# A change to a kernel

A Trainium2 kernel in Tile. Each change is traced through the code before it is run; then its result is given, and at the end why.

## The inputs

From the reference program:

~~~python
D_MODEL = 1024
BATCH = 1
SEQ = 512
DEPTH = 2
N_META = 16
CHUNK = 64
PAD = CHUNK - N_META
D_FF = 2816
EPS = 1e-6
N_MIXERS = 2
N_RET = (DEPTH + 1) // 2
N_GLA = DEPTH // 2
RET_HEADS = 4
RET_DK = D_MODEL // RET_HEADS
RET_DV = 2 * D_MODEL // RET_HEADS
RET_IN = 2 * D_MODEL + 4 * D_MODEL
ROPE_BASE = 10000.0
GLA_HEADS = 4
GLA_DK = D_MODEL // 2 // GLA_HEADS
GLA_DV = D_MODEL // GLA_HEADS
GLA_RANK = 16
GLA_TAU = 16.0
GLA_HK = GLA_HEADS * GLA_DK
GLA_HV = GLA_HEADS * GLA_DV
GLA_IN = 2 * GLA_HK + 2 * GLA_HV + GLA_RANK
kernel_name = "hybrid_retnet_gla_macaron_meta"
_drawn_inputs = setup_inputs
def setup_inputs(seed: int = 0) -> dict:
    key = jax.random.key(seed)
    ks = jax.random.split(key, 20)
    nrm = lambda k, shape, fan_in: jax.random.normal(k, shape, jnp.float32) * (fan_in ** -0.5)
    gain = lambda k, shape: 1.0 + 0.01 * jax.random.normal(k, shape, jnp.float32)
    return {
        "x": jax.random.normal(ks[0], (BATCH, SEQ, D_MODEL), jnp.float32),
        "meta_tokens": jax.random.normal(ks[1], (N_META, D_MODEL), jnp.float32),
        "norm_ffn1": gain(ks[2], (DEPTH, D_MODEL)),
        "ffn1_w_in": nrm(ks[3], (DEPTH, D_MODEL, 2 * D_FF), D_MODEL),
        "ffn1_w_out": nrm(ks[4], (DEPTH, D_FF, D_MODEL), D_FF),
        "norm_mix": gain(ks[5], (DEPTH, D_MODEL)),
        "norm_ffn2": gain(ks[6], (DEPTH, D_MODEL)),
        "ffn2_w_in": nrm(ks[7], (DEPTH, D_MODEL, 2 * D_FF), D_MODEL),
        "ffn2_w_out": nrm(ks[8], (DEPTH, D_FF, D_MODEL), D_FF),
        "ret_w_in": nrm(ks[9], (N_RET, D_MODEL, RET_IN), D_MODEL),
        "ret_head_norm": gain(ks[10], (N_RET, RET_HEADS, RET_DV)),
        "ret_w_out": nrm(ks[11], (N_RET, RET_HEADS * RET_DV, D_MODEL), RET_HEADS * RET_DV),
        "gla_w_in": nrm(ks[12], (N_GLA, D_MODEL, GLA_IN), D_MODEL),
        "gla_w_gate": nrm(ks[13], (N_GLA, GLA_RANK, GLA_HK), GLA_RANK),
        "gla_b_gate": 0.1 * jax.random.normal(ks[14], (N_GLA, GLA_HK), jnp.float32),
        "gla_head_norm": gain(ks[15], (N_GLA, GLA_HEADS, GLA_DV)),
        "gla_w_out": nrm(ks[16], (N_GLA, GLA_HV, D_MODEL), GLA_HV),
        "final_norm": gain(ks[17], (D_MODEL,)),
    }
def setup_inputs(seed=0):
    import zlib
    import numpy as np
    out = dict(_drawn_inputs(seed))
    spreads = {}
    factors = {'norm_ffn1': 6.463,
     'norm_mix': 3.266,
     'norm_ffn2': 26.076,
     'ret_head_norm': 31.301,
     'gla_b_gate': 3.061,
     'gla_head_norm': 64.0,
     'final_norm': 32.907}
    for name, (base, spread) in spreads.items():
        noise = np.random.default_rng([zlib.crc32(name.encode()), seed]).standard_normal(out[name].shape)
        drawn = base * np.exp(spread * noise) if base else spread * noise
        out[name] = __import__('jax').numpy.asarray(drawn.astype(out[name].dtype))
    for name, factor in factors.items():
        out[name] = (out[name] * factor).astype(out[name].dtype)
    return out
~~~

## The kernel

This version passes the check below. Parts that the changes do not touch are left out, as marked.

~~~python
import collections
from contextlib import ExitStack
import numpy as np
import concourse.bass as bass
import concourse.tile as tile
from concourse import mybir
from concourse._compat import with_exitstack
F32 = mybir.dt.float32
F32R = mybir.dt.float32r
I32 = mybir.dt.int32
AF = mybir.ActivationFunctionType
ALU = mybir.AluOpType
P = 128
HP = P // 2
D = 1024
KD = D // P
NM = 16
MR = 32
T = 528
EPS = 1e-6
NF = 22
# ... lines 22 to 42 left out
class Weights:
# ... lines 44 to 47 left out
    def __init__(self, tc, ctx, raw_bufs=7, pair_bufs=3, bufs=7):
        self.nc, self.tc = tc.nc, tc
        self.behind = None
        self.raw_pool = ctx.enter_context(tc.tile_pool(name="wraw", bufs=raw_bufs))
        self.pair_pool = ctx.enter_context(tc.tile_pool(name="wpair", bufs=pair_bufs))
        self.pool = ctx.enter_context(tc.tile_pool(name="wsplit", bufs=bufs))
# ... lines 54 to 60 left out
        self.split = self.taken = self.keys = 0
    def add(self, key, ap):
        c = self.keys
        self.keys += 1
        for o in range(0, ap.shape[1], PW):
            part = ap[:, o:o + PW]
            self.loads["raw"].append(((c, o), len(self.plan), (part,)))
            self.plan.append((key, c, o, part.shape[1], None))
    def add_unit(self, key, ap1, ap2, order, parted=False):
# ... lines 70 to 73 left out
        self.loads["pair"].append((c, len(self.plan), (a["a11"], a["a22"], a["a21"]), parted))
        for q in ("a11", "a12", "a22"):
            self.loads["raw"].append(((c, q), len(self.plan), (a[q],)))
        for q in order:
            self.plan.append((key + (q,), c, q, n, order))
    def _load(self):
        nc = self.nc
        for kind, loads in self.loads.items():
            while self.begun[kind] < min(self.over[kind] + self.room[kind], len(loads)):
                c, first, aps, *parted = loads[self.begun[kind]]
                if kind == "pair" and first > self.split + 3 * len(self.UNIT):
# ... lines 85 to 87 left out
                    t = self.pair_pool.tile([P, 2, PW], F32, tag="pair", name=f"pair{c}")[:, :, :n]
# ... lines 89 to 100 left out
    def _split(self, upto):
        V = self.nc.vector
        while self.split < min(upto, len(self.plan)):
            i = self.split
# ... lines 105 to 117 left out
            hi = home[0].tile([P, PW], F32R, tag="hi", name=f"whi{i}")
            lo = home[0].tile([P, PW], F32R, tag="lo", name=f"wlo{i}")
            with ExitStack() as order_:
                if self.behind and i < self.FRONT:
                    for ins in self.behind:
                        order_.enter_context(self.tc.issue_after(ins.ins))
                self.nc.scalar.copy(hi[:, :n], raw)
                V.tensor_sub(lo[:, :n], raw, hi[:, :n].bitcast(F32))
            self.parts[i] = (hi, lo)
            self.split += 1
# ... lines 128 to 143 left out
    def get(self, key):
# ... lines 145 to 151 left out
        assert self.split >= i + n
        return [(j,) + self.parts.pop(j) for j in range(i, i + n)]
    @staticmethod
    def at(w, c):
        _, hi, lo = w[c // PW]
# ... lines 157 to 163 left out
    def more(self, pool, n, ahead):
        self.homes.append((pool, n, set()))
# ... lines 166 to 171 left out
def trunk(ctx, tc, a):
    nc = tc.nc
    V, S, G = nc.vector, nc.scalar, nc.gpsimd
    const = ctx.enter_context(tc.tile_pool(name="const", bufs=1))
    resid = ctx.enter_context(tc.tile_pool(name="resid", bufs=1))
    upool = ctx.enter_context(tc.tile_pool(name="upool", bufs=1))
    tmp = ctx.enter_context(tc.tile_pool(name="tmp", bufs=2))
    acc = ctx.enter_context(tc.tile_pool(name="acc", bufs=2, space=bass.MemoryType.PSUM))
    W = Weights(tc, ctx)
    def ffn_steps(last, late):
# ... lines 182 to 185 left out
        groups = LAST_GROUPS if last else GROUPS
        for gi, (f0, f1) in enumerate(groups):
            for f in range(max(f0, NPL), f1, 2):
                steps.append(("i", "g", f))
                steps += outs
                outs = []
                steps.append(("i", "u", f))
            plain = last and gi == len(groups) - 1
            outs = [("l" if plain else "o", gi, d) for d in range(0, KD, 1 if plain else 2)]
        return steps + outs
    def plan_ffn(w_in, w_out, layer, which, last=False, late=False):
        first = True
        for kind, a_, b_ in ffn_steps(last, late):
# ... lines 199 to 208 left out
            elif kind == "i":
                W.add_unit(key, w_in[layer, o], w_in[layer, o + 1], W.FIRST if first else W.UNIT,
                           last and b_ == LAST_GROUPS[1][0])
                first = False
            else:
                f0, f1 = (LAST_GROUPS if last else GROUPS)[a_]
                c = slice(f0 * P, f1 * P)
                if kind == "o":
                    W.add_unit(key, w_out[layer, b_, :, c], w_out[layer, b_ + 1, :, c], W.UNIT, last and a_ == 0)
# ... lines 218 to 276 left out
        return resid.tile([P, 2, T], F32, tag=f"x{k}", name=f"x{k}")
# ... lines 278 to 296 left out
    idle = acc.tile([P, 2, 512], F32, tag="acc", name="idle")[:, 0, :].rearrange("p (n c) -> p n c", c=P)
# ... lines 298 to 302 left out
    S.activation(ngains, gains, AF.Copy, scale=-1.0)
# ... lines 304 to 309 left out
        return tc.high_priority(offset=HEAD_START)
    count = [0]
    pend = collections.deque()
    def later(n, fn):
        pend.append([n, fn])
# ... lines 315 to 328 left out
    def psum_pool(banks):
        count[0] += 1
        other["banks"], other["turn"], other["ring"] = banks, 0, None
        return tc.tile_pool(name=f"psum{count[0]}", bufs=1, space=bass.MemoryType.PSUM)
# ... lines 333 to 336 left out
        return acc.tile([P, 2, 512], F32, tag="acc", name=name)
# ... lines 338 to 348 left out
    def split(hi, lo, src):
        S.copy(hi, src)
        V.tensor_sub(lo, src, hi.bitcast(F32))
    def rsqrt_rows(sq, parts, width, name, finish):
# ... lines 353 to 360 left out
        ms = tmp.tile([P, 8], F32, tag="ms", name=f"ms_{name}")
        V.tensor_scalar(ms[:w, :nj], st[:w, :nj], 1.0 / width, EPS, ALU.mult, ALU.add)
        r = tmp.tile([P, 8], F32, tag="r", name=f"r_{name}")
        G.tensor_tensor(r[:w, :nj], ms[:w, :nj], half_neg[:w, :nj], ALU.pow)
        dg = tmp.tile([P, T], F32, tag="hf", name=f"dg_{name}")
# ... lines 366 to 368 left out
        def spread(q):
            bc = bank(f"bc_{name}{q}")
            nc.tensor.matmul(bc[:, :np_], lhsT=ones[:w, :], rhs=dg[:w, q * np_:(q + 1) * np_], start=True, stop=True)
            finish(bc, q)
        return [lambda q=q: spread(q) for q in range(parts)]
    def enter(gcol, by, lag=1, lag2=1):
# ... lines 375 to 377 left out
        sq = tmp.tile([P, T], F32, tag="sqa", name=f"sqa_{name}", bufs=1)
# ... lines 379 to 387 left out
        def squared(d, ahead=False):
            if d == 0:
                S.activation(sq[:, t0:], x[0][:, t0:], AF.Square)
            else:
                t = tmp.tile([P, T], F32, tag="hf" if ahead and d in (1, 5) else "sg", name=f"sq_{name}_{d}")
                act = S.activation(t[:, t0:], x[d][:, t0:], AF.Square)
                if ahead and d == 1:
                    odd.append(t)
                    return
                o = odd[0] if ahead and d % 2 else sq
                last = act, V.tensor_add(o[:, t0:], o[:, t0:], t[:, t0:])
                if ahead and d == KD - 1:
                    last = act, V.tensor_add(sq[:, t0:], sq[:, t0:], o[:, t0:])
# ... lines 401 to 405 left out
            return last if d else None
        def feed(d, ins):
# ... lines 408 to 410 left out
            if d == KD - 1:
                with tc.issue_after(ins.ins):
# ... lines 413 to 416 left out
        def stats():
# ... lines 418 to 420 left out
            for b0, w, nb, _ in by:
# ... lines 422 to 426 left out
                cols.append(col)
                col += nb
            dg = tmp.tile([P, T], F32, tag="hf", name=f"dg_{name}")
            for (b0, w, nb, m), c in zip(by, cols):
                ms = tmp.tile([P, 8], F32, tag="ms", name=f"ms_{name}{c}")
# ... lines 432 to 435 left out
                ins = V.tensor_tensor(dg[:w, b0:b0 + m].rearrange("p (j t) -> p j t", j=nb),
                                      ident[:w, :n].unsqueeze(1).broadcast_to([w, nb, n]),
                                      r.unsqueeze(2).broadcast_to([w, nb, n]), ALU.mult)
            W.behind = (ins,)
            def spread():
                for b0, w, nb, m in by:
                    bc = bank(f"bc_{name}_{b0}")
                    nc.tensor.matmul(bc[:, :m], lhsT=ones[:w, :], rhs=dg[:w, b0:b0 + m], start=True, stop=True)
                    S.copy(rb[:, b0:b0 + m], bc[:, :m])
# ... lines 445 to 448 left out
        S.activation(hi, src, AF.Copy, scale=by_row)
# ... lines 450 to 460 left out
    def u_sums(pool, name, halves, normed, hi, lo):
# ... lines 462 to 466 left out
        split(hi[:, :, :wd], lo[:, :, :wd], t)
# ... lines 468 to 470 left out
    def unit_steps(key, name, order, halves, nk, rhs, places, row1, c22, c21, behind=None):
        started, hold = set(), {}
        first = order == W.FIRST
        def step(q):
# ... lines 475 to 480 left out
            for k in range(nk):
                with tc.issue_after(behind.ins) if behind else ExitStack():
# ... lines 483 to 487 left out
            with urgent():
                if q == "s1":
                    S.copy(s_[:, 0], to["Z"])
                elif q == "a11":
                    S.copy(ab[:, int(first)], X)
                    if first:
                        V.tensor_sub(ab[:, 0], ab[:, 1], s_[:, 1])
                elif q == "s2":
                    S.copy(s_[:, 1] if first else ab[:, 1], X)
# ... lines 497 to 503 left out
    def unit(key, name, order, halves, nk, rhs, pool, row1, c22, c21, behind=None):
# ... lines 505 to 510 left out
        for st in unit_steps(key, name, order, halves, nk, rhs, places, row1, c22, c21, behind):
# ... lines 512 to 522 left out
    def ffn(which, layer, halves, gcol, feed, late=False):
# ... lines 524 to 526 left out
        with tc.tile_pool(name=f"h_{me}", bufs=4) as hp, tc.tile_pool(name=f"t_{me}", bufs=1) as tp, \
                tc.tile_pool(name=f"u_{me}", bufs=3) as up_, psum_pool(4) as pp:
# ... lines 529 to 551 left out
            def renorm():
                for h, r0, r1 in ((0, a0, a1), (1, a0, a1), (1, b0, b1)):
                    for j in range(2):
                        k = 4 * h + 2 * j
                        split(uha[:, k:k + 2, r0:r1], ula[:, k:k + 2, r0:r1], normed[j][:, :, 1 - h, r0:r1])
            def gates(f):
                return [tmp.tile([P, T], F32, tag="sg", name=f"g{me}{f + i}") for i in range(2)]
# ... lines 559 to 563 left out
            def hidden(f, y, part=None):
                gi = [g[0] <= f < g[1] for g in groups].index(True)
                if feed is None and gi == len(groups) - 1:
                    h = hp.tile([P, 2, 2, T], F32R, tag="H", name=f"h{me}{f}")
                    for i in range(2):
                        split(pair(h[:, 0, i, :], halves), pair(h[:, 1, i, :], halves), y[:, 2 - 2 * i:4 - 2 * i])
                elif part == 1:
                    h, t = halfway.pop()
                    hi, lo = h[:, 0, :, :wd], h[:, 1, :, :wd]
                    with urgent():
                        split(hi[:, :2], lo[:, :2], y[:, :2])
                    V.tensor_sub(t[:, 0], y[:, 1], y[:, 3])
                    split(hi[:, 3], lo[:, 3], t[:, 0])
                    t_sums(t, None, None, y[:, 0])
                    split(hi[:, 6], lo[:, 6], t[:, 3])
                else:
# ... lines 580 to 582 left out
                    if part is None:
                        t_sums(t, y[:, 1:3], y[:, 3], y[:, 0])
                        split(hi[:, :3], lo[:, :3], y[:, :3])
                        split(hi[:, 3:], lo[:, 3:], t)
                    else:
                        with urgent():
                            split(hi[:, 2], lo[:, 2], y[:, 2])
                            V.tensor_sub(t[:, 1], y[:, 2], y[:, 3])
                            split(hi[:, 4], lo[:, 4], t[:, 1])
                            V.scalar_tensor_tensor(t[:, 2], y[:, 1], -1.0, t[:, 1], ALU.mult, ALU.subtract)
                            split(hi[:, 5], lo[:, 5], t[:, 2])
                        halfway.append((h, t))
# ... lines 595 to 598 left out
            def evac(f, outs):
                sg = tmp.tile([P, T], F32, tag="sg", name=f"sg{me}{f}")
# ... lines 601 to 606 left out
                up = tmp.tile([P, T], F32, tag="hf", name=f"hf{me}{f}")
# ... lines 608 to 615 left out
                if f % 2:
                    todo.append((f - 1, y))
# ... lines 618 to 640 left out
            def plain_first():
                ps, out = zip(*[halves_of(f"p{me}{s}0") for s in "gu"])
                for q in range(2):
                    ws = [W.get((which, layer, "p", s, 0, q)) for s in "gu"]
                    for k in range(KD // 2 * q, KD // 2 * (q + 1)):
                        for i in range(2):
                            with tc.issue_after(ins.ins) if k == 0 and i == 1 else ExitStack():
                                for hf, (r0, r1) in enumerate(halves):
                                    ins = mm3(ps[i][hf], *W.at(ws[i], k % (KD // 2) * P), uh[k][:, r0:r1],
# ... lines 650 to 653 left out
                return dict(zip("gu", out))
# ... lines 655 to 669 left out
            def unit_u(f, g, first):
                y = []
                last = feed and f + 2 == NF
                def row1(ab, qz):
# ... lines 674 to 676 left out
                    if last:
                        hidden(f, y[0], 0)
                def c22(c, s):
                    y.append(gated(f))
# ... lines 681 to 683 left out
                def c21(c):
                    V.scalar_tensor_tensor(y[0][:, 0], c, -1.0, g[1][:, a0:a1], ALU.mult, ALU.mult)
                    if last:
# ... lines 687 to 689 left out
                if f < NPL:
                    todo.append((f, y[0]))
                elif not last:
                    hidden(f, y[0])
            def unit_o(gi, d, behind):
# ... lines 695 to 698 left out
                def row1(ab, qz):
                    o = pair(x[d], halves)
                    V.scalar_tensor_tensor(o, ab, -0.5, o, ALU.mult, ALU.add)
                    ins = V.scalar_tensor_tensor(o, qz, -0.5, o, ALU.mult, ALU.add)
                    if feed and gi == len(groups) - 1:
                        feed(d, ins)
# ... lines 705 to 708 left out
                def c21(c):
                    o = x[d + 1][:, a0:a1]
                    ins = V.scalar_tensor_tensor(o, c, 0.5, o, ALU.mult, ALU.add)
                    if feed and gi == len(groups) - 1:
                        feed(d + 1, ins)
                unit((which, layer, "o", gi, d), f"{me}o{gi}{d}", W.UNIT, halves, len(hs), rhs, up_, row1, c22, c21, behind)
            first, outs, g = True, {}, []
            steps = ffn_steps(feed is None, late)
            for n, (kind, a_, b_) in enumerate(steps):
                if kind == "p":
# ... lines 719 to 736 left out
                    elif not late and f >= NPL - 2:
                        g.append(evac(f, outs))
# ... lines 739 to 758 left out
    def out_steps(name, key, hh, hl, halves, scale, feed, per=1, part=None):
# ... lines 760 to 774 left out
        def step(d):
# ... lines 776 to 780 left out
            with urgent():
                ins = V.scalar_tensor_tensor(xv, ps[d][:, :len(halves), :wd], scale, xv, ALU.mult, ALU.add)
            if feed:
                feed(d, ins)
# ... lines 785 to 788 left out
    def out_last(key, hh, hl, halves, scale):
# ... lines 790 to 795 left out
        def evac(d, hf):
# ... lines 797 to 800 left out
            else:
                t = tmp.tile([P, T], F32, tag="hf", name=f"sqf{hf}_{d}")
# ... lines 803 to 810 left out
        def first_half(bc, _):
            r0, r1 = halves[0]
            for q in range(4):
                y = tail_[:, 2 + q, :2 * wd]
                for i in range(2):
                    d = 2 * q + i
                    V.scalar_tensor_tensor(y[:, i * wd:(i + 1) * wd], x[d][:, r0:r1], gains[:, G_FIN + d:G_FIN + d + 1], bc[:, :wd],
# ... lines 818 to 836 left out
        for d in range(KD - tail, KD):
            ps[d].append((bank(f"pl2_{d}") if d % 2 else acc_tile(f"pl2_{d}")[:, 0, :])[:, :wd])
# ... lines 839 to 842 left out
            last = evac(d, 1)
# ... lines 844 to 853 left out
        for i, sq in enumerate((sqa[1], last)):
            for j in range(2):
                ins = nc.tensor.matmul(st[:, j:j + 1], lhsT=sq[:, j * P:(j + 1) * P], rhs=ones[:, 0:1],
                                       start=(i + j == 0), stop=(i == 1), skip_group_check=True)
        with tc.issue_after(ins.ins):
            for d in range(KD - 4, KD):
                turn(d)
        ms = tmp.tile([P, 8], F32, tag="ms", name="ms_fb")
        V.tensor_scalar(ms[:, :2], st[:, :2], 1.0 / D, EPS, ALU.mult, ALU.add)
        r = tmp.tile([P, 8], F32, tag="r", name="r_fb")
        G.tensor_tensor(r[:, :2], ms[:, :2], half_neg[:, :2], ALU.pow)
        for b in range(2):
            for j in range(2):
                ys = (tmp.tile([P, T], F32, tag="hf", name=f"yb{j}{b}") if j else
# ... lines 868 to 876 left out
    def retention(feed):
        with tc.tile_pool(name="retp", bufs=1) as rp, tc.tile_pool(name="wmore", bufs=2) as wp, psum_pool(4) as pp:
# ... lines 879 to 897 left out
            def renorm(r0, r1):
                for k in range(0, KD, 2):
                    split(uha[:, k:k + 2, r0:r1], ula[:, k:k + 2, r0:r1],
# ... lines 901 to 909 left out
            def head(h):
                qk = {}
                def rope_pair(s):
                    t = [(rp if s == "k" else tmp).tile([P, T], F32, tag=f"gs{m}" if s == "k" else "sg",
# ... lines 914 to 918 left out
                    def c21(c):
                        S.copy(t[1][:, a0:a1], c)
# ... lines 921 to 923 left out
                    pa, pb = [tmp.tile([P, T], F32, tag="hf", name=f"r{i}{s}{h}") for i in "ab"]
# ... lines 925 to 930 left out
                    S.copy(qk[s, 0][0], pa)
# ... lines 932 to 934 left out
                    split(qk[s, 1][0], qk[s, 1][1], t[0])
                def rope(s):
# ... lines 937 to 940 left out
                    for m in range(2):
                        w = W.get(("rqk", (0 if s == "q" else 8) + 2 * h + m))
                        ps, views = halves_of(f"p{s}{h}{m}", "qk".index(s) * 2 + m)
                        outs.append(views)
# ... lines 945 to 955 left out
                    for m, (ca, cb, op) in enumerate(((0, 1, ALU.subtract), (1, 0, ALU.add))):
                        pa = tmp.tile([P, T], F32, tag="sg", name=f"ra{s}{h}{m}")
                        pb = tmp.tile([P, T], F32, tag="hf", name=f"rb{s}{h}{m}")
# ... lines 959 to 963 left out
                        split(qk[s, m][0], qk[s, m][1], pa)
                vt, sgs, v, sc_parts = [], [], [], []
                def values():
                    if h == 0:
                        for m in range(4):
                            w = W.get(("rv", h, m))
                            ps, views = halves_of(f"pv{h}{m}", m)
                            vt.append(rp.tile([P, T], F32, tag=f"gs{m}", name=f"vt{h}{m}"))
# ... lines 972 to 978 left out
                            for o, view in views:
                                S.copy(view(vt[m]), o)
# ... lines 981 to 983 left out
                    for m0 in (0, 2):
# ... lines 985 to 989 left out
                        def c21(c, m0=m0):
                            S.copy(vt[m0 + 1][:, a0:a1], c)
                        unit(("rv", h, m0), f"rv{h}{m0}", W.UNIT, HALVES, 4, rhs_u, rp, row1, c22, c21)
                def turn(j):
# ... lines 994 to 1001 left out
                    else:
                        split(v[0][:jw, j, :], v[1][:jw, j, :], tv[:jw, :])
                def score(j):
# ... lines 1005 to 1018 left out
                    split(dst[0], dst[1], sc[:jw, :len(segs), :n])
# ... lines 1020 to 1041 left out
                def pv(into):
                    sqs = tmp.tile([P, T], F32, tag="sqa", name=f"osq{h}", bufs=1)
                    for m in range(4):
# ... lines 1045 to 1056 left out
                        t = sqs if m == 0 else tmp.tile([P, T], F32, tag="sg", name=f"osq{h}{m}")
# ... lines 1058 to 1064 left out
                def stats(sqs, fin, lag=4, order=(0, 1)):
                    spread = rsqrt_rows(sqs, 2, RDV, f"ro{h}", lambda bc, q: fin(bc, *HALVES[q]))
# ... lines 1067 to 1082 left out
                if h < RH - 1:
# ... lines 1084 to 1091 left out
                    def fin(bc, q0, q1):
                        for m in range(4):
                            t = tmp.tile([P, T], F32, tag="hf", name=f"og{h}{m}{q0}")[:, :q1 - q0]
                            V.tensor_mul(t, sgs[m][:, q0:q1], bc[:, :q1 - q0])
                            split(og[h][0][m][:, q0:q1], og[h][1][m][:, q0:q1], t)
                    later(2, lambda: stats(sqs, fin))
                    tables(h + 1, nc.scalar)
                else:
                    steps()
                    ob = [rp.tile([P, T], F32, tag=f"q{m // 2}{m % 2}", name=f"ob{m}") for m in range(4)]
                    def into(m, o, r):
                        V.tensor_scalar(ob[m][:, r[0]:r[1]], o, gain(m), None, ALU.mult)
                    sqs = pv(into)
                    result()
                    def fin(bc, q0, q1):
                        for m in range(4):
                            V.tensor_mul(ob[m][:, q0:q1], ob[m][:, q0:q1], bc[:, :q1 - q0])
                    def use(m, r0, r1, sg):
                        V.tensor_mul(sg, sg, ob[m][:, r0:r1])
                        split(og[h][0][m][:, r0:r1], og[h][1][m][:, r0:r1], sg)
# ... lines 1112 to 1120 left out
            assert not W.homes.pop()[2]
    def gla(feed):
        with tc.tile_pool(name="glap", bufs=1) as gp, psum_pool(2) as pp, \
                tc.tile_pool(name="spill", bufs=1, space=bass.MemoryType.DRAM) as dp_:
# ... lines 1125 to 1132 left out
            def sums(k):
                un = gp.tile([P, 2, T], F32, tag=f"gohl{k}", name=f"gun{k}")
                normed.append(un)
# ... lines 1136 to 1141 left out
                t01, t23 = [tmp.tile([P, T], F32, tag=i, name=f"gt{i}{k}").rearrange("p (h t) -> p h t", h=2)
# ... lines 1143 to 1147 left out
                tl.append(resid.tile([P, 4, 264], F32R, tag=f"x{k}", name=f"gtl{k}"))
                split(th[:, k, :2], tl[k][:, :2], t01)
                split(th[:, k, 2:], tl[k][:, 2:], t23)
            def renorm():
                with urgent():
                    for m in range(4):
                        r0, r1 = HALVES[0]
                        split(uh[m][:, r0:r1], ul[m][:, r0:r1], normed[m][:, 1, r0:r1])
                for m in range(4, KD):
                    split(uh[m], ul[m], normed[m - 4][:, 0])
            def unit_of(key, name, *outs):
                rhs = quarters(HALVES, th, tl)
                def places():
                    wd = T // 2
                    return (pp.tile([P, 512], F32, tag="bank1", name=f"X{name}")[:, :wd],
                            pp.tile([P, 2, 512], F32, tag="acc", name=f"QZ{name}")[:, :, :wd],
                            *[tmp.tile([P, T], F32, tag=i, name=f"gs{i}{name}").rearrange("p (h t) -> p h t", h=2)
                              for i in ("sg", "hf")])
                return unit_steps(key, name, W.UNIT, HALVES, 4, rhs, places, *outs)
            parts = ((slice(NM, T // 2), slice(0, T // 2 - NM)), (slice(0, T // 2), slice(T // 2 - NM, 512)))
# ... lines 1168 to 1188 left out
            def gate_inner():
                ps, pq = acc_tile("pg_gz"), acc_tile("pg_gq_0")
                for half in range(2):
                    ws = [W.get(("gz", half)), W.get(("gq", 0, half))]
                    hi, lo = [t.rearrange("p (k c) -> p k c", c=P)[:, :, 3 * MR:] for t in ws[0][0][1:]]
                    S.copy(hi, lo)
                    for k in range(KD // 2 * half, KD // 2 * (half + 1)):
                        c = k % (KD // 2) * P
                        hi, _ = W.at(ws[0], c)
                        both = [(P, uh[k]), (3 * MR, ul[k])]
                        for q, (q0, q1) in enumerate(GHALVES):
                            for n, (m, u) in enumerate(both if k < KD - 1 else both[::-1]):
                                nc.tensor.matmul(ps[:m, q, :q1 - q0], lhsT=hi[:, :m], rhs=u[:, q0:q1],
                                                 start=k + n == 0, stop=k + n == KD, skip_group_check=True)
                        mm3(pq[:, 0, :], *W.at(ws[1], c), uh[k][:, NM:], ul[k][:, NM:], k == 0, k == KD - 1)
                        if k in (2, 5):
                            hook()
                    for w in ws:
                        W.free(w)
                        hook()
                drain_pending()
                z = tmp.tile([P, T], F32, tag="hf", name="gz")
                for q, (q0, q1) in enumerate(GHALVES):
                    V.tensor_mul(z[:, q0:q1], ps[:, q, :q1 - q0], rb[:, q0:q1])
                S.copy(zs, z)
                V.tensor_sub(zs[MR:2 * MR], z[MR:2 * MR], zs[MR:2 * MR].bitcast(F32))
                qk_done(("gq", 0), pq)
            ab = gp.tile([P, 4, T], F32, tag="v0", name="gab")
            def gate(h):
                if h == 0:
                    gw["w"] = W.get(("gw",))
                    _, hi, lo = gw["w"][0]
                    S.copy(hi[2 * MR:3 * MR], lo[2 * MR:3 * MR])
                if h in (0, 3):
                    ps = [bank(f"gate{h}{q}")[:, :264] for q in range(2)]
                    views = [(ps[q], lambda t, r=r: t[:, r[0]:r[1]]) for q, r in enumerate(HALVES)]
                else:
                    t = acc_tile(f"gate{h}")
                    ps = [t[:, q, :264] for q in range(2)]
                    views = [(t[:, :, :264], lambda t: pair(t, HALVES))]
                for q, (q0, q1) in enumerate(HALVES):
                    nc.tensor.matmul(ps[q], lhsT=W.at(gw["w"], h * P)[0], rhs=zs[:, q0:q1], start=True, stop=True)
                b = gains[:, G_BG + h:G_BG + h + 1]
                for o, view in views:
                    S.activation(view(ab[:, h, :]), o, AF.Abs, bias=b)
                    V.tensor_scalar(view(A[:, h, :]), o, b, 0.0, ALU.add, ALU.min)
                if h == 3:
                    W.free(gw["w"])
            def gates():
                S.activation(ab, ab, AF.Exp, scale=-1.0)
                S.activation(ab, ab, AF.Ln, bias=1.0)
                for j in range(2):
                    V.tensor_sub(A[:, 2 * j:2 * j + 2], A[:, 2 * j:2 * j + 2], ab[:, 2 * j:2 * j + 2])
                    S.activation(A[:, 2 * j:2 * j + 2], A[:, 2 * j:2 * j + 2], AF.Exp, scale=1.0 / 16.0)
            pairs = [{}, {}]
            FIRST = (0, 768, 512, 1152)
            def begin(p):
                pr = pairs[p]
                if "Q" not in pr:
                    pr["Q"] = gp.tile([P, 2, 512], F32, tag="Q", name=f"Q{p}")
                    pr["K"] = gp.tile([P, 2, 512], F32, tag="K", name=f"K{p}")
                    pr["Km"] = gp.tile([P, 2, 3 * MR], F32, tag="Km", name=f"Km{p}")
                    V.memset(pr["Km"], 0.0)
            def qk_unit(kind, p):
                begin(p)
                pr = pairs[p]
                o = pr["Q" if kind == "gq" else "K"]
                def row1(ab, qz):
                    for hf, (src, dst) in enumerate(parts):
                        V.tensor_add(o[:, 0, dst], ab[:, hf, src], qz[:, hf, src])
                    if kind == "gk":
                        V.tensor_add(pr["Km"][:, 0, :NM], ab[:, 0, :NM], qz[:, 0, :NM])
                def c22(c, s):
                    V.tensor_add(o[:, 1, parts[1][1]], c, s)
# ... lines 1263 to 1269 stand in the diff
                p, j = h // 2, h % 2
                pr = pairs[p]
                begin(p)
                with urgent():
                    if kind == "gq":
                        V.scalar_tensor_tensor(pr["Q"][:, j, :], ps[:, 0, :], float(P) ** -0.5, rb[:, NM:],
                                               ALU.mult, ALU.mult)
                    else:
                        V.tensor_mul(pr["K"][:, j, :].rearrange("p (b t) -> p b t", b=2), banks(ps), pair(rb, XHALVES))
                        V.tensor_mul(pr["Km"][:, j, :NM], ps[:, 0, :NM], rb[:, :NM])
            held = []
            def levels(p, filler):
                pr = pairs[p]
                Qt, Kt, Km_ = pr["Q"], pr["K"], pr["Km"]
                Pd = gp.tile([P, 2, 512], F32, tag="Pd", name=f"Pd{p}")
                tot = A[:, 2 * p:2 * p + 2, NM:]
                def tile_scores(name, s):
                    ps = acc_tile(name)
                    for j in range(2):
                        for J in range(4):
                            q = Qt[:, j, J * P:(J + 1) * P]
                            if s:
                                q = q.rearrange("p (n two s) -> p n two s", two=2, s=s)[:, :, 1, :]
                            n = HP if s else P
                            nc.tensor.matmul(ps[:, j, J * P:J * P + n], lhsT=Kt[:, j, J * P:(J + 1) * P],
                                             rhs=q, start=(J == 0), stop=(J == 3),
                                             skip_group_check=True)
                    return ps.rearrange("p h (J i) -> p (h J) i", i=P)
                def block_scores(name, s):
                    ps = acc_tile(name)
                    blocks = range(P // (2 * s))
                    for j in range(2):
                        for n in blocks:
                            k0 = 2 * s * n
                            for J in range(4):
                                nc.tensor.matmul(ps[k0:k0 + s, j, J * P:J * P + s],
                                                 lhsT=Kt[:, j, J * P + k0:J * P + k0 + s],
                                                 rhs=Qt[:, j, J * P + k0 + s:J * P + k0 + 2 * s],
                                                 start=(J == 0), stop=(J == 3), skip_group_check=True)
                    for n in blocks:
                        k0 = 2 * s * n
                        S.copy(pd_v[k0:k0 + s, :, k0 + s:k0 + 2 * s],
                               ps.rearrange("p h (J i) -> p (h J) i", i=P)[k0:k0 + s, :, :s])
                filler()
                pd_v = Pd.rearrange("p h (J i) -> p (h J) i", i=P)
                ps = tile_scores(f"lv{p}_0", 0)
                qm = V.tensor_mul(Qt, Qt, tot)
                V.tensor_tensor(pd_v, ps, ident.unsqueeze(1).broadcast_to([P, 8, P]), ALU.mult)
                filler(2)
                def advance(s, tot, keys=True):
                    nb = 512 // (2 * s)
                    new = gp.tile([P, 2, nb], F32, tag=f"tot{s}", name=f"tot{p}_{s}") if keys else None
                    for j in range(2):
                        tv = tot[:, j, :].rearrange("p (n two) -> p n two", two=2)
                        qv = Qt[:, j, :].rearrange("p (n two s) -> p n two s", two=2, s=s)
                        kv = Kt[:, j, :].rearrange("p (n two s) -> p n two s", two=2, s=s)
                        V.tensor_tensor(qv[:, :, 1, :], qv[:, :, 1, :],
                                        tv[:, :, 0:1].broadcast_to([P, nb, s]), ALU.mult)
                        if keys:
                            V.tensor_tensor(kv[:, :, 0, :], kv[:, :, 0, :],
                                            tv[:, :, 1:2].broadcast_to([P, nb, s]), ALU.mult)
                            with tc.issue_after(qm.ins):
                                V.tensor_tensor(new[:, j, :], tv[:, :, 0], tv[:, :, 1], ALU.mult)
                    return new
                s, lv = 1, 0
                while s <= 64:
                    if s >= BLOCKS:
                        block_scores(f"lv{p}_{s}", s)
                        tot = advance(s, tot)
                        filler()
                        s *= 2
                        continue
                    ps = tile_scores(f"lv{p}_{s}", s)
                    tot = advance(s, tot)
# ... lines 1344 to 1356 left out
                for i in range(2):
                    dst = [t[:, :, 128:1152].rearrange("p h (J i) -> p h J i", J=2)[:, i, :, :P] for t in PF]
                    split(dst[0], dst[1], ps[:, i, :256].rearrange("p (J i) -> p J i", J=2))
# ... lines 1360 to 1367 left out
                for J, o in enumerate((256, 896)):
                    split(PF[0][:, :, o:o + 256], PF[1][:, :, o:o + 256], ps[:, :, J * 256:(J + 1) * 256])
                advance(256, tot, keys=False)
                mt = A[:, 2 * p:2 * p + 2, :NM]
                kmv = Km_[:, :, :NM]
                with tc.issue_after(qm.ins):
                    for s in (1, 2, 4, 8):
                        nb = NM // (2 * s)
# ... lines 1376 to 1385 left out
                S.copy(Km_[:, :, MR:].rearrange("p h (g i) -> p h g i", i=MR),
# ... lines 1387 to 1391 left out
                for J in range(4):
                    o = FIRST[J]
                    split(PF[0][:, :, o:o + P], PF[1][:, :, o:o + P], Pd[:, :, J * P:(J + 1) * P])
                PM = gp.tile([P, 2, 512], F32R, tag="K", name=f"PM{p}")[:3 * MR]
                S.copy(PM, ps)
                V.tensor_sub(PM[MR:2 * MR], ps[MR:2 * MR], PM[MR:2 * MR].bitcast(F32))
                pr.update(PF=PF, PM=PM)
            def values(p):
                pr = pairs[p]
                pr["v"] = [gp.tile([P, 5, 512], F32R, tag=f"v{i}", name=f"v{i}{p}") for i in range(2)]
# ... lines 1402 to 1412 left out
                for j in range(2 * p):
# ... lines 1414 to 1420 left out
                    def c21(c, j=j):
                        S.copy(vt[j, 1][:, :T // 2], c)
                        meta(j, 1)
                    steps.extend(unit_of(("gv", 2 * p + j), f"gv{p}{j}", row1, c22, c21))
                for j in range(2 - 2 * p):
                    for m in range(2):
                        for hf in range(2):
                            def step(j=j, m=m, hf=hf):
# ... lines 1429 to 1435 left out
                                if hf == 1:
                                    begin_v()
                                    S.copy(pair(vt[j, m], HALVES), hold["ps"][:, :, :264])
# ... lines 1439 to 1441 left out
                            steps.append(step)
                def turn(jt):
                    t0, n = (T, 3 * MR) if jt == 0 else (NM + (jt - 1) * P, P)
# ... lines 1445 to 1448 left out
                    hi, lo = [t[:n, jt, :] for t in pr["v"]]
                    if jt:
                        split_scaled(hi, lo, tv, sc if p else rc[:, jt - 1:jt])
                    else:
                        S.copy(hi, tv)
                        V.tensor_sub(hi[2 * MR:], tv[2 * MR:], hi[2 * MR:].bitcast(F32))
                def turns():
                    ring, other["ring"] = other["ring"], collections.deque(("bank0", "bank1"))
                    for jt in range(5):
                        turn(jt)
                    other["ring"] = ring
                steps.append(turns)
                return steps
            def gate_steps(p):
                pr = pairs[p]
                pr["sg"] = {}
                steps = []
                for j in range(1 - p):
                    for m in range(2):
                        def step(j, m, half, hold):
                            if half == 0:
                                hold["w"] = W.get(("gg", 2 * p + j, m))
                                hold["ps"] = acc_tile(f"gg{p}{j}{m}")[:, 0, :]
                            for k in range(KD // 2 * half, KD // 2 * (half + 1)):
                                mm3(hold["ps"], *W.at(hold["w"], k * P), uh[k][:, NM:], ul[k][:, NM:], k == 0, k == KD - 1)
                            if half == 0:
                                hook()
                                return
                            W.free(hold["w"])
                            hook()
                            sg = gp.tile([P, 512], F32, tag=f"gsg{m}", name=f"gsg{p}{j}{m}")
                            V.tensor_mul(sg, hold["ps"], rb[:, NM:])
                            S.activation(sg, sg, AF.Silu)
                            pr["sg"][j, m] = sg
                        hold = {}
                        steps.extend(lambda j=j, m=m, half=half, hold=hold: step(j, m, half, hold) for half in range(2))
                for j in range(1 - p, 2):
                    sgs = []
                    def begin_g(j=j, sgs=sgs):
                        if not sgs:
                            sgs.extend(gp.tile([P, 512], F32, tag=f"gsg{m}", name=f"gsg{p}{j}{m}") for m in range(2))
                            pr["sg"].update({(j, m): sgs[m] for m in range(2)})
                        return sgs
                    def row1(ab, qz, begin_g=begin_g):
                        o = begin_g()[0]
                        for hf, (src, dst) in enumerate(parts):
                            V.tensor_add(o[:, dst], ab[:, hf, src], qz[:, hf, src])
                        S.activation(o, o, AF.Silu, scale=-1.0)
                    def c22(c, s, begin_g=begin_g):
                        o = begin_g()[1][:, parts[1][1]]
                        V.tensor_add(o, c, s)
                        S.activation(o, o, AF.Silu)
                    def c21(c, begin_g=begin_g):
                        S.activation(begin_g()[1][:, parts[0][1]], c[:, parts[0][0]], AF.Silu)
                    steps.extend(unit_of(("gg", 2 * p + j), f"gg{p}{j}", row1, c22, c21))
                return steps
            def pv(p, j):
                pr = pairs[p]
                h = 2 * p + j
                po = acc_tile(f"go{h}")
                vh, vl = pr["v"]
                for m in range(2):
                    c = slice(j * 256 + m * P, j * 256 + (m + 1) * P)
                    todo = [(1 + J, pr["PF"], slice(FIRST[J], FIRST[J] + 512 - J * P), slice(J * P, 512))
                            for J in range(4)]
                    for n, (jt, Pt, src, dst) in enumerate(todo):
                        mm3(po[:, m, dst], vh[:, jt, c], vl[:, jt, c], Pt[0][:, j, src], Pt[1][:, j, src],
                            n == 0, False)
                    nc.tensor.matmul(po[:, m, :], lhsT=vh[:3 * MR, 0, c], rhs=pr["PM"][:, j, :], start=False, stop=True)
                ob = gp.tile([P, 2, 512], F32, tag="Pd", name=f"gob{h}")
                s2 = tmp.tile([P, T], F32, tag="sg", name=f"gs2{h}")
                s1 = tmp.tile([P, T], F32, tag="sqa", name=f"gs1{h}", bufs=1)
                S.activation(s1[:, :512], po[:, 0, :], AF.Square)
                S.activation(s2[:, :512], po[:, 1, :], AF.Square)
                for m in range(2):
                    gc = gains[:, G_GH + 2 * h + m:G_GH + 2 * h + m + 1]
                    V.scalar_tensor_tensor(ob[:, m, :], po[:, m, :], gc, pr["sg"][j, m], ALU.mult, ALU.mult)
                V.tensor_add(s1[:, :512], s1[:, :512], s2[:, :512])
                def fin(bc, _):
                    ts = [tmp.tile([P, 528], F32, tag="hf", name=f"gt{h}{m}") for m in range(2)]
# ... lines 1529 to 1538 stand in the diff
                            both = two(2 * j + m, f"gohl{h}{m}")
                            oh, ol = both[:, 0], both[:, 1]
                        else:
# ... lines 1542 to 1548 stand in the diff
            def run(steps):
                for st in steps:
                    st()
            gate_inner()
            proj_tiles([("gk", 0)], qk_done, lambda: [gate(h) for h in range(3)])
            gate(3)
            gates()
            for k in range(2):
                sums(k)
            other["turn"] += 1
            proj_tiles([("gq", 1), ("gk", 1)], qk_done)
            def out_step(dp):
                og = pairs[0]["og"]
                w = W.get(("go", 0, dp))
                for dd in range(2):
                    d = 2 * dp + dd
                    ps = acc_tile(f"gout{d}")
                    for k in range(4):
                        c = (dd * 4 + k) * P
                        oh, ol = og[k // 2, k % 2]
                        mm3(ps[:, 0, :], *W.at(w, c), oh[:, NM:], ol[:, NM:], k == 0, k == 3)
                    if dd == 1:
                        W.free(w)
                    hook()
                    V.tensor_add(x[d][:, NM:], ps[:, 0, :], x[d][:, NM:])
            n = len(W.UNIT)
            queue = collections.deque(values(0))
            g = gate_steps(0)
            queue.extend(g[:-n])
            pieces, credit = 1.0, [0.0]
            def filler(n=1):
                credit[0] += n * pieces
                while credit[0] >= 1.0:
                    credit[0] -= 1.0
                    if queue:
                        queue.popleft()()
            levels(0, filler)
            for k in range(2, 4):
                sums(k)
            run(queue)
            renorm()
            other["banks"], other["ring"] = 0, collections.deque(("bank0",))
            st = pv(0, 0)
            run(g[-n:4 - n])
            sp = st()
            run(g[4 - n:])
            sp()
            st = pv(0, 1)
# ... lines 1597 to 1603 stand in the diff
            levels(1, filler)
            run(queue)
            st = pv(1, 0)
            run(g[n:n + 4])
            sp = st()
            run(g[n + 4:])
            for k in range(4):
                xs[k] = stream(k)
                nc.sync.dma_start(xs[k], spilt[k])
            x[:] = [xs[d % 4][:, d // 4, :] for d in range(KD)]
            sp()
            st = pv(1, 1)
            other["banks"], other["ring"] = 2, collections.deque(("bank0", "bank1"))
            out_step(0)
            sp = st()
            out_step(1)
            sp()
            out_step(2)
            out_step(3)
            og = pairs[1]["og"]
            hh = [og[j, m][0] for j in range(2) for m in range(2)]
            hl = [og[j, m][1] for j in range(2) for m in range(2)]
            out_proj("g1", lambda dp: ("go", 1, dp), hh, hl, (TOKENS,), 1.0, feed, per=2)
    feed = enter(G_F1, BY_P, 4)
    W.fetch(2)
    for d in range(KD):
        feed.scaled(d)
    W.fetch()
    for d in range(KD):
        W.behind = feed.squared(d, True)
    ffn("f1", 0, HALVES, G_F1, enter(G_MIX, BY_JT), True)
    retention(enter(G_F2, BY_P))
    ffn("f2", 0, HALVES, G_F2, enter(G_F1 + 8, BY_P))
    ffn("f1", 1, HALVES, G_F1 + 8, enter(G_MIX + 8, BY_P, 1, 3))
    gla(enter(G_F2 + 8, BY_P[:1], 1, 2))
    ffn("f2", 1, XHALVES, G_F2 + 8, None)
def _constants():
    f32 = np.float32
    half = 128
    inv = (f32(1.0) / (f32(10000.0) ** np.linspace(0.0, 1.0, half, dtype=f32))).astype(f32)
    ang = (np.arange(T, dtype=f32)[None, :] * inv[:, None]).astype(f32)
    cos, sin = np.cos(ang).astype(np.float64), np.sin(ang).astype(np.float64)
    rope = np.zeros((RH, 2, P, 2, T), f32)
    pos = np.arange(T, dtype=np.float64) - T / 2
    for h in range(RH):
        lg = np.log1p(-(2.0 ** (-5.0 - h)))
        q, k = np.exp(lg * pos), np.exp(-lg * pos) / 16.0
        for i, s in enumerate((q, k)):
            rope[h, i, :, 0], rope[h, i, :, 1] = cos * s, sin * s
    tri = np.stack([np.eye(P), np.triu(np.ones((P, P)))]).astype(f32)
    j, i = np.arange(P)[:, None], np.arange(P)[None, :]
    lmask = [((j >> n) % 2 == 0) & ((i >> n) == (j >> n) + 1) for n in range(NMASK)]
    lmask = np.stack([m[:, (i[0] >> n) % 2 == 1] for n, m in enumerate(lmask)], 1).astype(np.int32)
    return rope, tri, np.ascontiguousarray(lmask)
def _layout(i):
    f = {k: np.asarray(v) for k, v in i.items()}
    def cols(w, n):
        m = w.shape[1] // n
        return np.ascontiguousarray(w.reshape(KD, P, m, n).transpose(2, 1, 0, 3)).reshape(m, P, KD * n)
    out = {}
    out["xT"] = np.ascontiguousarray(np.concatenate([f["meta_tokens"], f["x"][0]], 0).T)
    for n in (1, 2):
        out[f"f{n}_in"] = np.stack([cols(f[f"ffn{n}_w_in"][l], P) for l in range(2)])
        wo = f[f"ffn{n}_w_out"].reshape(2, NF, P, KD, P)
        order = [[t for g in gs for i in range(2) for t in range(g[0] + i, g[1], 2)]
                 for gs in (GROUPS, LAST_GROUPS if n == 2 else GROUPS)]
        wo = np.stack([wo[l, order[l]] for l in range(2)])
        out[f"f{n}_out"] = np.ascontiguousarray(wo.transpose(0, 3, 2, 1, 4)).reshape(2, KD, P, NF * P)
    rw = f["ret_w_in"][0]
    out["ret_in"] = cols(rw, P)
    ro = f["ret_w_out"][0].reshape(4, 4, P, 4, 2, P)
    out["ret_o"] = np.ascontiguousarray(ro.transpose(0, 3, 2, 4, 1, 5)).reshape(4, 4, P, 1024)
    gw = f["gla_w_in"][0]
    z = np.zeros((D, 4, MR), gw.dtype)
# ... lines 1678 to 1706 left out
~~~

## The check

Each version is built for the chip and then run in the instruction-level simulator with its race detector on. The run must end, and the outputs must be finite and agree with the reference within bounds. A version can fail by a data race, a semaphore race, a deadlock, NaN or inf, wrong values, a read of memory that it has not written, or a refusal by the build. The simulator fills memory that was never written with NaN and refuses most reads of bytes that still belong to an earlier tile. Tile gives a tile its slot at its first write; tiles of one tag take their slots in the order in which the code first writes them, while other ready work may be reordered; a deadlock over slots is found when the kernel is built. The race detector takes semaphore waits and drains, with what follows from them, as order. Queue order serves between TensorE's matmuls and transposes, except in the row-tile case below; on another engine it does not order a compute instruction's write after an earlier compute instruction's read, whatever the distance. It also counts as data races, when nothing orders them, two engines on one PSUM bank and 32-partition quadrant, reads included; two matmuls from different row tiles of one tiling mode into one bank and quadrant; and two Pool instructions in which different Q7 cores both read or both write the same 16 partitions, the cores being counted from each operand's start partition. A wait on an engine's compute instruction covers its earlier compute instructions. Most reads of SBUF or PSUM bytes last written under another tensor's name are refused, padding included.

## Change 1, to the kernel above

~~~diff
--- before.py
+++ after.py
@@ -1263,7 +1263,7 @@
                 def c21(c):
                     S.copy(o[:, 1, parts[0][1]], c[:, parts[0][0]])
                     if kind == "gk":
-                        S.copy(pr["Km"][:, 1, :NM], c[:, :NM])
+                        pr["last"] = S.copy(pr["Km"][:, 1, :NM], c[:, :NM])
                 return unit_of((kind, 2 * p), f"{kind}{p}", row1, c22, c21)
             def qk_done(t, ps):
                 kind, h = t
@@ -1529,10 +1529,10 @@
                     for t, m in zip(ts, range(2)):
                         V.tensor_mul(t[:, :512], ob[:, m, :], bc)
                     if (p, j) == (0, 1):
-                        held.append(lambda: split_o(ts))
+                        held.append(lambda behind: split_o(ts, behind))
                     else:
                         split_o(ts)
-                def split_o(ts):
+                def split_o(ts, behind=None):
                     both = None
                     for t, m in zip(ts, range(2)):
                         if p == 0:
@@ -1542,7 +1542,9 @@
                             if m == 0:
                                 both = gp.tile([P, 4, T], F32R, tag=("A", "v0")[j], name=f"gohl{h}")
                             oh, ol = both[:, 2 * m, :], both[:, 2 * m + 1, :]
-                        split(oh[:, NM:], ol[:, NM:], t[:, :512])
+                        with tc.issue_after(behind.ins) if behind else ExitStack():
+                            S.copy(oh[:, NM:], t[:, :512])
+                        V.tensor_sub(ol[:, NM:], t[:, :512], oh[:, NM:].bitcast(F32))
                         pr["og"][j, m] = (oh, ol)
                 pr.setdefault("og", {})
                 return lambda: rsqrt_rows(s1[:, :512], 1, 256, f"go{h}", fin)[0]
@@ -1597,7 +1599,7 @@
             later(3, lambda st=st: later(3, st()))
             for kind in ("gq", "gk"):
                 run(qk_unit(kind, 1))
-            held.pop()()
+            held.pop()(pairs[1]["last"])
             g = gate_steps(1)
             queue = collections.deque(values(1) + g[:n])
             pieces = 5.0 / 3.0
~~~

### Trace

1. Hunks in order.
 - `c21` of `qk_unit` stores the handle of the Km copy (ACT, source is the unit's product, destination tag "Km") in `pr["last"]`.
 - `held` now keeps a lambda taking `behind`, and `split_o` gains that argument.
 - `split(...)` becomes an `S.copy` inside `tc.issue_after(behind.ins)` followed by the same `V.tensor_sub`. The buffers are the `gt` tiles (`tmp`, tag "hf", 2 slots) and the `oh`/`ol` halves.
 - The call becomes `held.pop()(pairs[1]["last"])`. No shape, bank, pool or size changes.

2. Is `pairs[1]["last"]` set before it is read? `for kind in ("gq", "gk"): run(qk_unit(kind, 1))` traces both units. With kind "gk" the branch is taken and `pr = pairs[1]`. `begin` adds keys without clearing any. The key exists once the gk unit's c21 has been traced, and c21 belongs to the unit that `run` finishes. The call that passes no handle uses `ExitStack()`, so its arithmetic is unchanged.

3. Does the new form compute the same bytes? `split` is `S.copy(hi, src)` then `V.tensor_sub(lo, src, hi.bitcast(F32))`. The new lines do the same over `[:, NM:]` and `t[:, :512]`, 512 columns each. The copy reads SBUF on ACT and the subtraction reads SBUF on DVE, both legal, and Tile still sees the RAW edge from `oh`. Values match.

4. What does the edge add? For (p, j) = (0, 1), each of the two copies (m = 0, 1) must now follow the Km copy of gk on ACT. The Km copy is traced earlier, so program order alone gives no cycle. Slots can add a backward dependency, so the tag "hf" needs its turns counted.

5. Who takes "hf", in first-write order? `later(3, lambda st=st: later(3, st()))` precedes the two units. Each unit's `places` takes one "sg" and one "hf" tile. `n = len(W.UNIT)`, and the slices `g[-n:4 - n]` and `g[4 - n:]` fit seven products per unit. The hook lines in `unit_steps` and `later`'s counter are left out. The printed projection steps hook once per half (4 k x 3 products x 512 columns). At one hook per step:
 - gq unit, first steps: its "hf" tile is first written.
 - third hook: `st()` runs `rsqrt_rows`, whose `dg` takes "hf".
 - sixth hook, still inside gq's seven steps: `fin` writes `gt10` and `gt11`, both "hf".
 - gk unit: its own "hf" tile is the next one.

6. Do the two slots cover that? `tmp` has bufs=2. The gq tile ends with its unit and `dg` ends with the spread matmul, so `gt10` and `gt11` take both slots. The gk tile then needs one of them released. A release depends on all accessors, and the last accessors of `gt1m` are the copy and subtraction in `split_o`. Before the change that was harmless: `split_o`, although traced later, depended only on `gt` and its destination, so the scheduler could bring it forward.

7. With the edge, does the Km copy need the gk "hf" tile? That tile is one of the pair used as `s_` and `ab`. Printed lines write them with `S.copy(s_[:, 0], to["Z"])`, `S.copy(ab[:, int(first)], X)` and `S.copy(ab[:, 1], X)` for a non-first unit. X is one bank ("bank1") and Z is half of one "acc" tile, both in a bufs=1 pool. Later products into X or Z must wait until those copies have read them, and c21's product comes at the unit's end. The Km copy likely sits behind the copy that needs the slot. The exact step feeding c21 is left out.

8. Chain closed: gk's "hf" first write waits for a `gt` release; the release waits for the `split_o` copy; that copy waits by `issue_after` for `pr["last"]`; and `pr["last"]` waits for gk's unit, which waits for its "hf" tile. Nothing in it yields.

9. Could the count come out otherwise? Were `fin` to fire only after gk's "hf" first write, `gt` would queue behind that tile and the edge would be harmless. That would require fewer than six hooks in gq's seven steps. `held` must be filled by the pop, so at least six hooks occur in both units together; the printed lines do not exclude that slower rate.

10. Other places: the destinations from `two(2*j+m, ...)` are unchanged, and the new edge joins two instructions on ACT, so it creates no semaphore hazard. The subtraction still waits for its own copy. No uninitialised read appears.

11. Weighing: values and races look clean, and the one heavy finding is the slot cycle over "hf" with two slots, which would be found when the kernel is built. It rests on one hook per unit step, the likely reading. The forecast is a deadlock, with a remaining chance that the hidden hook count places `fin` later.

Verdict before the run: it deadlocks (chance of passing: 30 in 100).

### Result

The version deadlocked.

~~~text
DeadlockException: Deadlock detected!
Tile x0_22280 (needed by I-22281, InstDMACopy from kernel.py::1614) is waiting for a slot of tag 'x0' (without tag= or offset=, a tile's tag is its name) of pool 'resid' (bufs=1); all of that tag's slots are held by gtl0_20190.
Tile x1_22282 (needed by I-22283, InstDMACopy from kernel.py::1614) is waiting for a slot of tag 'x1' (without tag= or offset=, a tile's tag is its name) of pool 'resid' (bufs=1); all of that tag's slots are held by gtl1_20203.
Tile x2_22284 (needed by I-22285, InstDMACopy from kernel.py::1614) is waiting for a slot of tag 'x2' (without tag= or offset=, a tile's tag is its name) of pool 'resid' (bufs=1); all of that tag's slots are held by gtl2_20873.
Tile x3_22286 (needed by I-22287, InstDMACopy from kernel.py::1614) is waiting for a slot of tag 'x3' (without tag= or offset=, a tile's tag is its name) of pool 'resid' (bufs=1); all of that tag's slots are held by gtl3_20886.
Tile pair178_21476 (needed by I-21477, InstDMACopy from kernel.py::90) is waiting for a slot of tag 'pair' of pool 'wpair' (bufs=3); all of that tag's slots are held by pair175_20977, pair176_21178, pair177_21330.
Tile Xgv10_21456 (needed by I-21460, InstMatmult from kernel.py::325) is waiting for a slot of tag 'bank1' of pool 'psum11' (bufs=1); all of that tag's slots are held by Xgk1_21310.
Tile gshfgk1_21313 (needed by I-21353, InstTensorCopy from kernel.py::490) is waiting for a slot of tag 'hf' of pool 'tmp' (bufs=2); all of that tag's slots are held by gt10_21284, gt11_21285.
Tile QZgv10_21457 (needed by I-21492, InstMatmult from kernel.py::325) is waiting for a slot of tag 'acc' of pool 'psum11' (bufs=1); all of that tag's slots are held by QZgk1_21311.
Tile whi920_21472 (needed by I-21474, InstTensorCopy from kernel.py::124) is waiting for a slot of tag 'hi' of pool 'wsplit' (bufs=7); all of that tag's slots are held by whi912_21302, whi914_21347, whi915_21366, whi916_21385, whi917_21402, whi918_21419, whi919_21438.
[cut]
~~~

## Trying a fix

Steps 6 to 8 found it: `gshfgk1` waits on "hf" in `tmp` (bufs=2), held by `gt10` and `gt11`, whose copies in `split_o` wait by `issue_after` for the gk unit's last copy. The repair must keep those held tiles outside the unit's ring.

~~~diff
--- before.py
+++ after.py
@@ -1526,5 +1526,6 @@
                 V.tensor_add(s1[:, :512], s1[:, :512], s2[:, :512])
                 def fin(bc, _):
-                    ts = [tmp.tile([P, 528], F32, tag="hf", name=f"gt{h}{m}") for m in range(2)]
+                    ts = [gp.tile([P, 512], F32, tag=f"gsg{m}", name=f"gt{h}{m}") if (p, j) == (0, 1) else
+                          tmp.tile([P, 528], F32, tag="hf", name=f"gt{h}{m}") for m in range(2)]
                     for t, m in zip(ts, range(2)):
                         V.tensor_mul(t[:, :512], ob[:, m, :], bc)
~~~

`gt10` and `gt11` move to "gsg0" and "gsg1", whose previous tiles are last read by `pv(0, 1)` before `fin` and whose printed successors start in `levels(1, filler)`. "hf" then serves gq, `dg` and gk, so the Km copy no longer needs `split_o`. Each slot already holds 512 float32 columns, so printed sizes add no space. A left-out user of "gsg" tags or a second slot cycle remains possible, but neither looks likely. Chance of passing: 87 in 100.

The patched version passed the check.

The run confirms that, with `gt10` and `gt11` in tags "gsg0" and "gsg1", the edge and the slots no longer deadlock; the patched version was not run on a chip. The patch cures the fault and keeps the edge. It gives up overlap: pair 1's first gate tiles now wait for `split_o`. "The repair must keep" is too strong: an edge from gq's last copy should also break this cycle, though that version was not run.

## Why change 1 failed

The deciding rule comes from the code and the message: a tile's slot is freed only after its last accessor, and an ordering edge can delay that accessor past a later claimant. Before the change the same two tiles were held, but `split_o` had no edge to the gk unit, so its reads could run and free a slot while that unit waited.

On a chip. The build stops while the instructions are being ordered, so no program exists and nothing reaches a chip.

The trace in hindsight. The forecast was right, and steps 6 to 8 decided it. Step 5 rested on a guess, since `later`'s counter and the hook lines are left out; the message's ids settle it, because both `gt` tiles are numbered before the gk unit's own. The same ids, and the wait itself, close the doubt in step 9. Step 7 left open which instruction claims the slot; the message names a TensorCopy. The exact step feeding c21 stays unseen. The patched version leaves the edge alone and changes only which slots are held across it.

To carry over. When an ordering edge is added to a deferred reader, list the slots its inputs hold, and check whether any instruction leading to the edge's source must first claim a slot of that same tag.
